# A change to a kernel

A Trainium2 kernel in Tile. Each change is traced through the code before it is run; then its result is given, and at the end why.

## The inputs

From the reference program:

~~~python
D_MODEL = 1024
BATCH = 1
SEQ = 1024
DEPTH = 4
N_MIXERS = 4
EPS = 1e-6
CONV_WIDTH = 1024
CONV_K = 3
FOX_HEADS = 8
FOX_HEAD_DIM = 128
FOX_WIDTH = FOX_HEADS * FOX_HEAD_DIM
Q_BLOCK = 128
GDN_HEADS = 8
GDN_HEAD_DIM = 128
GDN_WIDTH = GDN_HEADS * GDN_HEAD_DIM
GDN_CONV_K = 4
GDN_CHUNK = 64
SWA_HEADS = 16
SWA_KV_HEADS = 4
SWA_GROUP = SWA_HEADS // SWA_KV_HEADS
SWA_HEAD_DIM = 64
SWA_WIDTH = SWA_HEADS * SWA_HEAD_DIM
SWA_KV_WIDTH = SWA_KV_HEADS * SWA_HEAD_DIM
WINDOW = 128
ROPE_THETA = 10000.0
N_CONV_LAYERS = (DEPTH + 3) // 4
N_FOX_LAYERS = (DEPTH + 2) // 4
N_GDN_LAYERS = (DEPTH + 1) // 4
N_SWA_LAYERS = DEPTH // 4
kernel_name = "hybrid_interleaved_mixers"
_drawn_inputs = setup_inputs
def setup_inputs(seed: int = 0) -> dict:
    key = jax.random.key(seed)
    ks = jax.random.split(key, 24)
    f32 = jnp.float32
    D = D_MODEL
    def lin(k, shape):
        return jax.random.normal(k, shape, f32) * (shape[-2] ** -0.5)
    x = jax.random.normal(ks[0], (BATCH, SEQ, D), f32)
    offset = jax.random.randint(ks[1], (BATCH, 1), 0, 1024, dtype=jnp.int32)
    positions = offset + jnp.arange(SEQ, dtype=jnp.int32)[None, :]
    norm_w = 1.0 + 0.1 * jax.random.normal(ks[2], (DEPTH, D), f32)
    final_norm_w = 1.0 + 0.1 * jax.random.normal(ks[3], (D,), f32)
    conv_w_in = lin(ks[4], (N_CONV_LAYERS, D, 4 * CONV_WIDTH))
    conv_w_conv = jax.random.normal(ks[5], (N_CONV_LAYERS, CONV_K, CONV_WIDTH), f32) * (CONV_K ** -0.5)
    conv_w_out = lin(ks[6], (N_CONV_LAYERS, CONV_WIDTH, D))
    fox_w_in = lin(ks[7], (N_FOX_LAYERS, D, 4 * FOX_WIDTH + FOX_HEADS))
    fox_b_f = jax.random.uniform(ks[8], (N_FOX_LAYERS, FOX_HEADS), f32, 1.0, 5.0)
    fox_w_out = lin(ks[9], (N_FOX_LAYERS, FOX_WIDTH, D))
    gdn_w_in = lin(ks[10], (N_GDN_LAYERS, D, 4 * GDN_WIDTH + 2 * GDN_HEADS))
    gdn_w_conv = jax.random.normal(ks[11], (N_GDN_LAYERS, GDN_CONV_K, 3 * GDN_WIDTH), f32) * (GDN_CONV_K ** -0.5)
    gdn_a_log = jnp.log(jax.random.uniform(ks[12], (N_GDN_LAYERS, GDN_HEADS), f32, 1.0, 16.0))
    dt = jnp.exp(jax.random.uniform(ks[13], (N_GDN_LAYERS, GDN_HEADS), f32, math.log(1e-3), math.log(1e-1)))
    gdn_dt_bias = dt + jnp.log(-jnp.expm1(-dt))
    gdn_norm_w = 1.0 + 0.1 * jax.random.normal(ks[14], (N_GDN_LAYERS, GDN_HEAD_DIM), f32)
    gdn_w_out = lin(ks[15], (N_GDN_LAYERS, GDN_WIDTH, D))
    swa_w_in = lin(ks[16], (N_SWA_LAYERS, D, 2 * SWA_WIDTH + 2 * SWA_KV_WIDTH))
    swa_sinks = 0.5 * jax.random.normal(ks[17], (N_SWA_LAYERS, SWA_HEADS), f32)
    swa_w_out = lin(ks[18], (N_SWA_LAYERS, SWA_WIDTH, D))
    return {"x": x, "positions": positions, "norm_w": norm_w, "final_norm_w": final_norm_w,
            "conv_w_in": conv_w_in, "conv_w_conv": conv_w_conv, "conv_w_out": conv_w_out,
            "fox_w_in": fox_w_in, "fox_b_f": fox_b_f, "fox_w_out": fox_w_out,
            "gdn_w_in": gdn_w_in, "gdn_w_conv": gdn_w_conv, "gdn_a_log": gdn_a_log, "gdn_dt_bias": gdn_dt_bias,
            "gdn_norm_w": gdn_norm_w, "gdn_w_out": gdn_w_out,
            "swa_w_in": swa_w_in, "swa_sinks": swa_sinks, "swa_w_out": swa_w_out}
def setup_inputs(seed=0):
    import zlib
    import numpy as np
    out = dict(_drawn_inputs(seed))
    spreads = {}
    factors = {'swa_sinks': 22.402}
    for name, (base, spread) in spreads.items():
        noise = np.random.default_rng([zlib.crc32(name.encode()), seed]).standard_normal(out[name].shape)
        drawn = base * np.exp(spread * noise) if base else spread * noise
        out[name] = __import__('jax').numpy.asarray(drawn.astype(out[name].dtype))
    for name, factor in factors.items():
        out[name] = (out[name] * factor).astype(out[name].dtype)
    return out
~~~

## The kernel

This version passes the check below. Parts that the changes do not touch are left out, as marked.

~~~python
import itertools
import math
from contextlib import ExitStack
import numpy as np
import concourse.bass as bass
import concourse.tile as tile
from concourse import bass_utils, mybir
from concourse.masks import make_identity
from concourse._compat import with_exitstack
F32 = mybir.dt.float32
F32R = mybir.dt.float32r
I32 = mybir.dt.int32
# ... lines 13 to 17 left out
P = 128
D = 1024
S = 1024
NC_ = D // P
NH = 2
HT = S // NH
# ... lines 24 to 26 left out
NB = 3
# ... lines 28 to 36 left out
class Core:
    def __init__(self, ctx, tc, a):
# ... lines 39 to 46 left out
        self.small = ec(tc.tile_pool(name="small", bufs=2))
        self.ps = ec(tc.tile_pool(name="ps", bufs=1, space=PSUM))
        self.dram = ec(tc.tile_pool(name="dram", bufs=1, space=DRAM))
# ... lines 50 to 93 left out
    def psum(self, tag, bufs=None):
# ... lines 95 to 130 left out
    def mixtures(self, p, layer):
# ... lines 132 to 138 left out
        def keep(m, t, hi, lo):
            nc.scalar.copy(hi, t)
            nc.vector.tensor_tensor(lo, t, hi.bitcast(F32), op=ALU.subtract)
            self.mix[m].append((hi, lo))
# ... lines 143 to 145 left out
        for i in range(4):
            t = first_half(i, self.tmp("xr" if i % 2 else "hf", 2))
            nc.vector.tensor_tensor(t, self.last[i], t, op=ALU.subtract)
            m0.append(t)
# ... lines 150 to 160 left out
        for i in range(4):
            m2.append(self.tmp("xr" if i % 2 else "hf", 2))
# ... lines 163 to 227 left out
    def tmp(self, name, bufs=1):
# ... lines 229 to 249 left out
    def rms_rows(self, rs):
        nc = self.nc
        dg = self.tmp("hf", 2).rearrange("p (b k) -> p b k", k=P)
        nc.vector.tensor_tensor(
            dg, self.ident[:, :].unsqueeze(1).broadcast_to([P, 4, P]),
            rs[:, 0:4].unsqueeze(2).broadcast_to([P, 4, P]), op=ALU.mult)
# ... lines 256 to 268 left out
    def start(self, layer, wsrc, st):
        nc = self.nc
        x = self.a["x"]
        E = mybir.EngineType
        scratch = itertools.cycle(("t", "e", "e", "e"))
        bufs = {"t": 2, "e": EB}
        xb, raws = [], []
        for b in range(8):
            xb.append(st.tile([P, D], F32, name="xb", bufs=8))
# ... lines 278 to 283 left out
            for i in {3: (0, 1, 2), 7: (3,)}.get(b, ()) if wsrc else ():
                raws.append(self.raw_wk(wsrc[i // 2][i % 2 * 512:(i % 2 + 1) * 512, :], P))
# ... lines 286 to 306 left out
        with self.tc.manual_schedule(engines={E.PE, E.Activation, E.DVE}):
            for half in range(NH):
                ssqs.append(self.small.tile([P, 4, 2], F32, name="ssq"))
# ... lines 310 to 326 left out
            self.pre.append([self.split_w(raw, P) for raw in raws[2:3]])
            for half in range(NH):
                lows = []
                for c in range(NC_ + 1):
                    if c < NC_:
# ... lines 332 to 342 left out
                        lows.append((c, hf))
                    if c:
                        e, hf = lows.pop(0)
# ... lines 346 to 352 left out
                    if half == 0 and c == 7:
                        rb = self.rms_rows(rs)
                        self.rb.append(rb)
# ... lines 356 to 361 left out
    def out_half(self, half, wload, nxt):
# ... lines 363 to 367 left out
        for fo in range(0 if half else 3):
            w = wload(fo)
            early.append((w, (yield from self.proj_steps(w, half, cs=range(NC_ - 1)))))
        if early:
            yield 0
        for fo in range(NC_):
            xr = self.tmp("xr", 2)
            nc.sync.dma_start(out=xr, in_=self.xd[fo][half])
            if early:
                w, ps = early.pop(0)
# ... lines 378 to 406 left out
    def out_last(self, wload):
# ... lines 408 to 411 left out
        for qr in range(2):
# ... lines 413 to 416 left out
            for i, fo in enumerate(order):
# ... lines 418 to 423 left out
                if ends:
                    ends.pop(0)()
# ... lines 426 to 437 left out
            ends.append(lambda acc=acc, rs=rs: rs.append(self.stats(acc, 2)))
            ends.append(lambda bs=bs, rs=rs: self.rows_late(ots, 1, bs, 0, rs[0]))
# ... lines 440 to 472 left out
def layer_conv(k, out):
# ... lines 474 to 476 left out
    with k.tc.tile_pool(name="cv", bufs=2) as p:
# ... lines 478 to 505 left out
        for f in range(2):
            w = {}
            for n, off in (("c", 1), ("v", 2), ("b", 0), ("z", 3)):
                c0 = off * 1024 + f * P
                w[n] = k.pre.pop(0) if k.pre else k.load_w(w_in[:, c0:c0 + P])
            u, ts = new_u(), []
            for h in range(2):
# ... lines 513 to 516 left out
                ts.append(t)
# ... lines 518 to 529 left out
        with k.tc.manual_schedule(engines={mybir.EngineType.PE}):
# ... lines 531 to 534 left out
            for n, (f, q) in enumerate(quads):
# ... lines 536 to 542 left out
                def operands():
                    if ready:
                        yield ready.pop(0)
# ... lines 546 to 588 left out
def layer_fox(k, out):
# ... lines 590 to 593 left out
    with k.tc.tile_pool(name="fx", bufs=1) as p:
# ... lines 595 to 608 left out
        def wvalues(hd):
            w = []
            c0 = 2048 + hd * P
            for j in range(4):
# ... lines 613 to 626 left out
                w.append((hi, lo))
# ... lines 628 to 657 left out
        def gates():
            nc.vector.tensor_tensor(fl, fl, bf.unsqueeze(1).broadcast_to([P, 8, 8]), op=ALU.add)
# ... lines 660 to 675 left out
        for hd in range(8):
            if hd == 0:
                ks, qs = ks0, qs0
                wv = wvalues(0)
                ks.append(finish(keys(wk_, 1)))
                qs.append(finish(queries(wq, 1)))
# ... lines 682 to 688 left out
            nc.sync.dma_start(out=c_b, in_=cd[hd:hd + 1, :].broadcast_to([P, S]))
            c_m = p.tile([P, 8, P], F32, name="c_m", bufs=1)
            nc.gpsimd.tensor_tensor(c_m, c_b.rearrange("p (b k) -> p b k", k=P),
                                    k.cmask.unsqueeze(1).broadcast_to([P, 8, P]), op=ALU.add)
# ... lines 693 to 701 left out
            for j in range(4):
                pq = []
                for i in (2 * j, 2 * j + 1):
                    pq.append(fox_probs(k, p, i, qs, ks, c_b, c_m))
                ov = k.psum("ov")
                qw = 2 * P
                for kk in range(j + 1):
# ... lines 709 to 712 left out
                    for kb in (2 * kk, 2 * kk + 1):
# ... lines 714 to 720 left out
                        offs.append((kb, off, at - off))
# ... lines 722 to 736 left out
def fox_probs(k, p, i, qs, ks, c_b, c_m):
# ... lines 738 to 747 left out
    for k0 in range(0, n, HT):
# ... lines 749 to 766 left out
        out.append((lg, w))
# ... lines 768 to 806 left out
def layer_swa(k, out):
    nc = k.nc
    w_in = k.a["swa_w_in"][0]
    with k.tc.tile_pool(name="sw", bufs=1) as p:
# ... lines 811 to 854 left out
        def split_keys(m, h):
            a = ka.pop(h)
# ... lines 857 to 866 left out
        def queries(w, g, h):
# ... lines 868 to 870 left out
            for u in range(2):
                q = p.tile([P, HT], F32R, name="qst", bufs=4)
                src = slice(u * 64, u * 64 + 64)
                hs = slice(odd * 64, odd * 64 + 64)
                ls = slice(64 - odd * 64, 128 - odd * 64)
                nc.scalar.copy(q[hs, :], a[src, :])
                if u == odd:
                    hsrc = q[hs, :]
# ... lines 879 to 883 left out
                pair.append(q)
# ... lines 885 to 916 left out
        for j in range(4):
# ... lines 918 to 923 left out
            wv.append((hi, lo))
# ... lines 925 to 929 left out
        with k.tc.manual_schedule(engines={mybir.EngineType.PE}):
            blks = {}
            def stage(n):
                if n in blks and next(blks[n], None) == "end":
                    del blks[n]
# ... lines 935 to 946 left out
            for n in range(64 + 4):
# ... lines 948 to 954 left out
                for s in range(3):
                    stage(n - (0, 2, 3)[s])
# ... lines 957 to 960 left out
                    if s == 2:
                        stage(n - 4)
# ... lines 963 to 975 left out
def swa_block(k, p, g, i, q, kk, vv, sk, band):
# ... lines 977 to 985 left out
    for kb in kbs:
        if runs and runs[-1][0] == kb // 4:
            runs[-1][2] += P
        else:
            runs.append([kb // 4, (kb % 4) * P, P])
# ... lines 991 to 999 left out
        hd = 2 * g + u
# ... lines 1001 to 1006 left out
    nc.gpsimd.tensor_tensor(lg[:, :, :n], lg[:, :, :n], st[:, 2, :].unsqueeze(2).broadcast_to([P, 2, n]), op=ALU.mult)
# ... lines 1008 to 1031 left out
class Gdn:
    def __init__(self, k, p):
# ... lines 1034 to 1037 left out
        self.kT_d, self.kd_d, self.E_d = dt("gkT"), dt("gkd"), dt("gE")
# ... lines 1039 to 1043 left out
    def gate_setup(self):
# ... lines 1045 to 1055 left out
        self.g_d, self.eg_d = (k.dram.tile([8, S], F32, name=n) for n in ("g_d", "eg_d"))
# ... lines 1057 to 1060 left out
    def gates(self):
# ... lines 1062 to 1064 left out
        for h in range(NH):
            ps = yield from k.proj_steps(self.wg, h, 16)
            lg.append(p.tile([P, HT], F32, name="cv", bufs=2)[0:16])
# ... lines 1068 to 1074 left out
        x, e, wt, q, eg = (tmp[:, i] for i in range(5))
        par = lambda i: pc[:, i, :].unsqueeze(2).broadcast_to([P, 8, 8])
# ... lines 1077 to 1098 left out
        nc.scalar.activation(flat(eg), ps[:, 0:64], AF.Exp)
# ... lines 1100 to 1102 left out
        nc.vector.scalar_tensor_tensor(cols[:, 2], beta, -1.0, eg, op0=ALU.mult, op1=ALU.mult)
        yield None
        for i, src in enumerate((G, eg)):
            nc.tensor.transpose(ps[0:64, 128 + i * P:128 + (i + 1) * P], flat(src), k.ident)
        for i, dst in enumerate((self.g_d, self.eg_d)):
# ... lines 1108 to 1113 left out
    def colb(self, q, hd, h):
        return self.col(q, hd, h).unsqueeze(2).broadcast_to([P, 4, P])
    def conv(self, w, grp, h, name, bufs):
        return finish(self.conv_steps(w, grp, h, name, bufs))
    def conv_steps(self, w, grp, h, name, bufs, cut=False):
# ... lines 1119 to 1154 left out
    def decay(self, hd, h):
        p, nc = self.p, self.nc
        b4 = lambda t: t.rearrange("p (c d) -> p c d", d=P)
        hs = slice(h * HT, (h + 1) * HT)
        E = p.tile([P, HT], F32, name="TT", bufs=NB)
        nc.sync.dma_start(out=E, in_=self.g_d[hd:hd + 1, hs].broadcast_to([P, HT]))
        yield
        nc.gpsimd.affine_select(out=b4(E), in_=b4(E), pattern=[[0, 4], [1, P]], compare_op=ALU.is_ge,
                                fill=-1e30, base=0, channel_multiplier=-1)
        yield
        for c in range(4):
            cs = slice(c * P, (c + 1) * P)
            nc.scalar.activation(E[:, cs], E[:, cs], AF.Exp, bias=self.col(1, hd, h)[:, c:c + 1])
        self.E[hd, h] = E
        yield
    def keys(self, hd, h, w):
        k, p, nc = self.k, self.p, self.nc
        b4 = lambda t: t.rearrange("p (c d) -> p c d", d=P)
        kr = yield from self.conv_steps(w, 8 + hd, h, "kT", NB, cut=True)
        yield
        nc.sync.dma_start(out=self.kT_d[hd][h], in_=kr)
        yield
        pt = self.to_tokens(kr)
        rk = self.sumsq(pt, "rk")
        nc.vector.tensor_scalar(rk, rk, EPS, None, op0=ALU.add)
        nc.gpsimd.tensor_tensor(rk, rk, k.mhalf[:, 0:4], op=ALU.pow)
        kq = p.tile([P, 4, 4], F32, name="kq", bufs=3)
        nc.vector.tensor_tensor(kq, self.cols[:, :, hd, h * 4:(h + 1) * 4],
                                rk.unsqueeze(1).broadcast_to([P, 4, 4]), op=ALU.mult)
        yield
        kd = p.tile([P, 4, P], F32, name="vb", bufs=2)
        for c in range(4):
            nc.scalar.mul(kd[:, c, :], pt[:, c, :], kq[:, 3, c:c + 1])
        nc.sync.dma_start(out=self.kd_d[hd][h], in_=kd)
        nc.gpsimd.tensor_copy(self.kg[:, hd * 2 + h, :], kq[:, 2, :])
        E = self.E.pop((hd, h))
        nc.gpsimd.tensor_tensor(b4(E), b4(E), rk.unsqueeze(2).broadcast_to([P, 4, P]), op=ALU.mult)
        nc.sync.dma_start(out=self.E_d[hd][h], in_=E)
        yield
        pb = k.psum("ov")
        nc.tensor.transpose(pb[0:4, 0:P], kq[:, 0, :], k.ident)
        row = p.tile([P, P], F32, name="sn", bufs=3)[0:4]
        nc.scalar.copy(row, pb[0:4, 0:P])
        nc.sync.dma_start(out=self.br_d[hd][h].rearrange("o (c t) -> (o c) t", t=P), in_=row)
        yield
        br = p.tile([P, HT], F32, name="qT", bufs=2)
        nc.sync.dma_start(out=br, in_=self.br_d[hd][h].broadcast_to([P, HT]))
        yield
        nc.gpsimd.tensor_tensor(br, br, E, op=ALU.mult)
        yield
        pa = k.psum("sc", 2)
        for c in range(4):
            cs = slice(c * P, (c + 1) * P)
            nc.tensor.matmul(pa[:, cs], kr[:, cs], kr[:, cs], start=True, stop=True)
        LT = p.tile([P, HT], F32, name="LT", bufs=3)
        nc.vector.tensor_tensor(LT, pa, br, op=ALU.mult)
        nc.sync.dma_start(out=self.chunks(self.LT_d[hd][h]), in_=LT.rearrange("p (c i) -> p c i", i=P))
        yield
        self.blocks(hd, h)
        yield
    def chunks(self, t):
        return bass.AP(tensor=t.tensor, offset=t.offset, ap=[[P, P], [P * 129, 4], [1, P]])
    def blocks(self, hd, h):
        if hd % 4 == 0 and h == 0:
            self.U = self.p.tile([P, 32, 32], F32, name="sU", bufs=2)
        at = (hd % 4) * 32 + h * 16
        src = self.LT_d[hd][h]
        diag = bass.AP(tensor=src.tensor, offset=src.offset, ap=[[32 * 129, 16], [P, 32], [1, 32]])
        self.nc.sync.dma_start(out=self.U[at:at + 16], in_=diag)
    def solve(self, b, U):
        p, nc = self.p, self.nc
        T = p.tile([P, 32, 32], F32, name="sT")
        nc.vector.memset(T, 0.0)
        nc.vector.memset(T.rearrange("p a b -> p (a b)")[:, 0:1024:33], 1.0)
        pr = p.tile([P, HT], F32, name="sp")
        for i in range(1, 32):
            step = HT // i
            for n0 in range(0, i, step):
                n1 = min(i, n0 + step)
                n = n1 - n0
                m = i - n0
                v = pr[:, :n * m].rearrange("p (n j) -> p n j", j=m)
                nc.vector.tensor_tensor(v, T[:, n0:i, n0:n1].rearrange("p j n -> p n j"),
                                        U[:, n0:i, i].unsqueeze(1).broadcast_to([P, n, m]), op=ALU.mult)
                yield
                nc.vector.tensor_reduce(T[:, i, n0:n1], v, axis=AX.X, op=ALU.add, negate=True)
            yield
        nc.sync.dma_start(out=self.T_d[b][0], in_=T)
        nc.vector.tensor_copy(U, T.rearrange("p i n -> p n i"))
# ... lines 1244 to 1250 stand in the diff
                break
    def loads(self, hd, h):
        k, p, nc = self.k, self.p, self.nc
        LT = p.tile([P, HT], F32, name="LT", bufs=3)
        nc.sync.dma_start(out=LT.rearrange("p (c i) -> p c i", i=P), in_=self.chunks(self.LT_d[hd][h]))
        TT = p.tile([P, 4, P], F32, name="TT", bufs=NB)
        nc.gpsimd.memset(TT, 0.0)
        T1 = p.tile([P, 4, 64], F32, name="T1", bufs=1)
        nc.gpsimd.memset(T1, 0.0)
        base = (hd % 4) * 32 + h * 16
        for q in range(4):
            qs = slice(32 * q, 32 * q + 32)
            src = [self.T_d[hd // 4][t][base:base + 16, :].rearrange("(c q) (r n) -> q r c n", q=4, n=32)[q] for t in range(2)]
            nc.sync.dma_start(out=TT[qs, :, qs], in_=src[1])
            if q < 3:
                nc.sync.dma_start(out=T1[qs, :, 32:64] if q == 1 else T1[qs, :, 0:32], in_=src[0])
        kT = p.tile([P, HT], F32, name="kT", bufs=NB)
        nc.sync.dma_start(out=kT, in_=self.kT_d[hd][h])
        return LT, TT, T1, kT
    def merge(self, LT, TT, T1):
        k, p, nc = self.k, self.p, self.nc
        LT = LT.rearrange("p (c i) -> p c i", i=P)
        ps = k.psum("pj")
        v32 = lambda a, rows: ps[rows, a:a + 128].rearrange("p (c n) -> p c n", n=32)
        fst = [slice(64 * q, 64 * q + 32) for q in range(2)]
        snd = [slice(64 * q + 32, 64 * q + 64) for q in range(2)]
        Q = p.tile([P, 4, 32], F32, name="Q", bufs=1)
        for q in range(2):
            for c in range(4):
                nc.tensor.matmul(v32(0, snd[q])[:, c, :], LT[fst[q], c, snd[q]], T1[fst[q], c, 0:32], start=True, stop=True)
        for q in range(2):
            nc.vector.tensor_scalar(Q[snd[q]], v32(0, snd[q]), -1.0, None, op0=ALU.mult)
        yield 16
        for c in range(4):
            nc.tensor.matmul(v32(128, snd[0])[:, c, :], TT[snd[0], c, snd[0]], Q[snd[0], c, :], start=True, stop=True)
        for q in range(2):
            for c in range(4):
                nc.tensor.matmul(v32(128, fst[q])[:, c, :], Q[snd[q], c, :], TT[snd[q], c, snd[q]], start=True, stop=True)
        nc.scalar.copy(T1[snd[0], :, 0:32], v32(128, snd[0]))
        for q in range(2):
            nc.scalar.copy(TT[fst[q], :, snd[q]], v32(128, fst[q]))
        yield 40
        lo, up = slice(0, 64), slice(64, 128)
        v64 = lambda rows: ps[rows, 256:512].rearrange("p (c n) -> p c n", n=64)
        for c in range(4):
            nc.tensor.matmul(v64(up)[:, c, :], LT[lo, c, up], T1[lo, c, :], start=True, stop=True)
        Q6 = p.tile([P, 4, 64], F32, name="Q6", bufs=1)
        nc.vector.tensor_scalar(Q6[up], v64(up), -1.0, None, op0=ALU.mult)
        yield 18
        for c in range(4):
            nc.tensor.matmul(v64(lo)[:, c, :], Q6[up, c, :], TT[up, c, up], start=True, stop=True)
        nc.scalar.copy(TT[lo, :, up], v64(lo))
        yield 44
    def wload(self, j, hd):
        if hd < 8:
            self.w[j] = self.k.load_w(self.w_in[:, j * 1024 + hd * P:j * 1024 + (hd + 1) * P])
    def prepare(self, hd, h):
# ... lines 1308 to 1317 stand in the diff
            while True:
                try:
                    yield next(steps)
                except StopIteration as e:
                    return e.value
                n += 1
                if n == vals:
                    yield from self.values()
# ... lines 1326 to 1331 stand in the diff
        if not first:
# ... lines 1333 to 1338 stand in the diff
        if nxt < 16:
            self.ahead.append(self.loads(nxt // 2, nxt % 2))
        sq = self.sumsq(self.to_tokens(q), "sq")
        nc.vector.tensor_scalar(sq, sq, EPS * 128.0, EPS * EPS * 128.0, op0=ALU.mult, op1=ALU.add)
        yield 43
        pq = k.psum("tr")
        for c in range(4):
            cs = slice(c * P, (c + 1) * P)
            nc.tensor.matmul(pq[:, cs], kT[:, cs], q[:, cs], start=True, stop=True)
            if c % 2:
                yield 43
        QK = p.tile([P, HT], F32, name="QK", bufs=2)
        nc.vector.tensor_tensor(QK, pq, E, op=ALU.mult)
        nc.gpsimd.tensor_tensor(q, q, eg, op=ALU.mult)
        self.vals.append((v, hd, h))
        self.prep[hd, h] = [kT, TT, q, sq, QK]
    def values(self):
        for v, hd, h in self.vals:
            vb = self.p.tile([P, 4, P], F32, name="vb", bufs=2)
            self.nc.vector.tensor_tensor(vb, self.to_tokens(v), self.colb(0, hd, h), op=ALU.mult)
            self.prep[hd, h].append(vb)
            yield 43
        self.vals = []
    def kd_load(self, n):
        if n < 64:
            kd = self.p.tile([P, P], F32, name="kd", bufs=3)
            self.nc.sync.dma_start(out=kd, in_=self.kd_d[n // 8][n // 4 % 2][:, (n % 4) * P:(n % 4 + 1) * P])
            self.kds.append(kd)
    def scan(self, hd, h):
        k, p, nc = self.k, self.p, self.nc
        kT, TT, qd, sq, QK, vb = self.prep.pop((hd, h))
        st = self.st if h else None
        so = p.tile([P, 4], F32, name="so", bufs=2)
        late = []
        for c in range(4):
            cs = slice(c * P, (c + 1) * P)
            n = h * 4 + c
            self.kd_load(hd * 8 + n + 2)
            kd = self.kds.pop(0)
            ps = k.psum("sc", 2)
            if st is None:
                r = vb[:, c, :]
            else:
                nc.tensor.matmul(ps[:, 0:P], kT[:, cs], st, start=True, stop=True)
                r = p.tile([P, P], F32, name="r", bufs=2)
                nc.vector.scalar_tensor_tensor(r, ps[:, 0:P], self.kg[:, hd * 2 + h, c:c + 1], vb[:, c, :],
                                               op0=ALU.mult, op1=ALU.add)
            yield MORE[0]
            nc.tensor.matmul(ps[:, P:2 * P], TT[:, c, :], r, start=True, stop=True)
            vn = p.tile([P, P], F32, name="vn", bufs=3)
            ins = nc.vector.tensor_copy(vn, ps[:, P:2 * P])
            with k.tc.issue_after(ins.ins):
                self.advance(1, 1)
            yield MORE[1]
            sn = None
            if n < 7:
                nc.tensor.matmul(ps[:, 2 * P:3 * P], kd, vn, start=True, stop=True)
                sn = p.tile([P, P], F32, name="sn", bufs=3)
                if st is None:
                    ins = nc.vector.tensor_copy(sn, ps[:, 2 * P:3 * P])
                else:
                    ins = nc.vector.scalar_tensor_tensor(sn, st, self.egl[:, hd, n:n + 1],
                                                         ps[:, 2 * P:3 * P], op0=ALU.mult, op1=ALU.add)
                with k.tc.issue_after(ins.ins):
                    self.advance(1, 1)
            late.append((c, st, vn))
            if c == 0:
                if self.tail:
                    yield from self.tail()
                ov = k.psum("ov")
            else:
                for e, s0, v0 in late:
                    es = slice(e * P, (e + 1) * P)
                    if s0 is not None:
                        nc.tensor.matmul(ov[:, es], qd[:, es], s0, start=True, stop=False)
                    nc.tensor.matmul(ov[:, es], QK[:, es], v0, start=(s0 is None), stop=True)
                for e, _, _ in late:
                    es = slice(e * P, (e + 1) * P)
                    jk = p.tile([P, P], F32, name="jk", bufs=1)
                    k.mark = nc.scalar.activation(jk, ov[:, es], AF.Square, accum_out=so[:, e:e + 1])
                late = []
            st = sn
            yield MORE[2]
        self.st = st
        nc.vector.scalar_tensor_tensor(so, so, 1.0 / 128.0, sq, op0=ALU.mult, op1=ALU.add)
        nc.gpsimd.tensor_tensor(so, so, k.mhalf[:, 0:4], op=ALU.pow)
        os_ = p.tile([P, 4, P], F32, name="os", bufs=1)
        nc.vector.tensor_tensor(os_, ov.rearrange("p (c d) -> p c d", d=P), so.unsqueeze(2).broadcast_to([P, 4, P]),
                                op=ALU.mult)
        def tail():
            pt = self.to_tokens(os_.rearrange("p c d -> p (c d)"))
            y = k.Y[hd][h]
            nc.vector.scalar_tensor_tensor(y, pt.rearrange("p c d -> p (c d)"), self.won, y, op0=ALU.mult, op1=ALU.mult)
            if hd == 7:
                k.split_y(7, h)
            yield
        self.tail = tail
# ... lines 1436 to 1442 stand in the diff
    with k.tc.tile_pool(name="gd", bufs=1) as p:
        g = Gdn(k, p)
        g.E = {}
        g.prep, g.kds, g.ahead, g.w, g.vals, g.tail, g.sol = {}, [], [], {}, [], None, {}
        run = lambda it: [None for _ in it]
        zs = {}
        none = iter(())
        def zraw(c, j):
            raw = p.tile([P, 4, P], F32, name="LT", bufs=3) if j else p.tile([P, 4, P], F32, name="os")
            k.nc.sync.dma_start(out=raw, in_=g.w_in[j * 512:(j + 1) * 512, 3 * 1024 + c * P:3 * 1024 + (c + 1) * P]
                                .rearrange("(c p) n -> p c n", p=P))
            return raw
        def zsplit(c, raw):
            hi = p.tile([P, 4, P], F32R, name="cv", bufs=2)
            lo = p.tile([P, 4, P], F32R, name="QK", bufs=2)
            k.nc.scalar.copy(hi, raw)
            k.nc.gpsimd.tensor_tensor(lo, raw, hi.bitcast(F32), op=ALU.subtract)
            zs.setdefault(c, []).append((hi, lo))
        raws = []
        def gate(c, h):
            load = h and c < 7
            if load:
                raws.append(zraw(c + 1, 1))
            for i, u in enumerate(k.gate2_steps(zs[c], c, h)):
                if i == 0 and not h and 0 < c < 7:
                    raws.append(zraw(c + 1, 0))
                if load and i % 4 == 3:
                    zsplit(c + 1, raws.pop(0))
                yield u
        for c in range(2):
            zs[c] = k.load_w(g.w_in[:, 3 * 1024 + c * P:3 * 1024 + (c + 1) * P])
        yield from gate(0, 0)
        half = gate(1, 0)
        for _ in range(BEFORE_STATS + BEFORE_NORM + AFTER_NORM - 8):
            yield next(half)
        g.gate_setup()
        E_ = mybir.EngineType
        def take(it, n=1):
            for _ in range(n):
                next(it, None)
        stages = {}
        def stage(n, count=1):
            take(stages.get(n, none), count)
        with k.tc.manual_schedule(engines={E_.PE}):
            other = k.gate2_steps(zs[0], 0, 1)
            for _ in range(8):
                take(half, 1)
                take(other, 1)
            take(half, 1)
            take(other, 1)
            gts = g.gates()
            take(gts, 17)
            zfill = itertools.chain(gate(1, 1), *(gate(c, h) for c in range(2, 8) for h in range(NH)))
            g.wload(1, 0)
            fill = itertools.chain(*(g.prepare(i // 2, i % 2) for i in range(16)),
                                   itertools.islice(out, 6), g.values(), out)
            stages[0] = g.keys(0, 0, g.w[1])
            stage(0, 5)
            take(gts)
            stage(0, 4)
            take(zfill, 10)
            take(gts)
            take(zfill, 3)
            take(gts)
            stage(0)
            late = g.decay(0, 0)
# ... lines 1509 to 1539 stand in the diff
                solve()
                take(zfill if n < 17 else fill, ZF if n < 10 else ZL - ZL // 2 if n < 17 else 5)
# ... lines 1542 to 1558 stand in the diff
                    step(n)
            step(16)
            g.ahead.append(g.loads(0, 0))
# ... lines 1562 to 1568 stand in the diff
            for i in range(16):
                while len(g.prep.get((i // 2, i % 2), ())) < 6:
                    next(fill)
                for j, extra in enumerate(g.scan(i // 2, i % 2)):
                    if i == 14 and j < 7:
                        k.split_y(j, 0)
                    quota = FILL // HOPS + (extra or 0)
                    while done < quota:
                        c = next(fill)
                        done += c
                        if c == 0:
                            assert i == 15 and j > 3
                    done -= quota
            for _ in range(3):
                next(out)
            run(g.tail())
            with k.tc.issue_after(k.mark.ins):
                for c in range(7):
                    k.split_y(c, 1)
    yield
W_OUT = {0: "conv_w_out", 1: "fox_w_out", 2: "gdn_w_out", 3: "swa_w_out"}
LAYERS = {0: layer_conv, 1: layer_fox, 2: layer_gdn, 3: layer_swa}
@with_exitstack
def hybrid(ctx, tc, layers, *aps):
    a = dict(zip(_INS + ["rope_cols", "out"], aps))
    k = Core(ctx, tc, a)
    if layers[0] != 0:
        with tc.tile_pool(name="st", bufs=1) as p:
            k.start(layers[0], None, p)
            for c in range(NC_):
                k.residual(c)
    if 3 in layers and 0 not in layers:
        with tc.tile_pool(name="rt", bufs=1) as p:
            rope_tables(k, p)
    outs, body = [], []
    for i, l in enumerate(layers):
        last = i == len(layers) - 1
        wload = lambda fo, keep=None, eng=None, l=l: k.load_w(a[W_OUT[l]][0, :, fo * P:(fo + 1) * P], eng=eng, keep=keep)
        nxt = None if last else layers[i + 1]
        outs.append([k.out_half(0, wload, nxt), k.out_last(wload) if last else k.out_half(1, wload, nxt)])
        body.append(LAYERS[l](k, outs[i][0]))
    for i, (first, second) in enumerate(outs):
        finish(body[i])
        if i == len(layers) - 1:
            k.fin = ctx.enter_context(tc.tile_pool(name="fin", bufs=1))
            body.append(iter(()))
        with tc.manual_schedule(engines={mybir.EngineType.PE}):
            for steps, other in ((first, second), (second, body[i + 1])):
                for c in steps:
                    for _ in range(-c):
                        next(other, None)
_INS = ["x", "positions", "norm_w", "final_norm_w", "conv_w_in", "conv_w_conv", "conv_w_out",
        "fox_w_in", "fox_b_f", "fox_w_out", "gdn_w_in", "gdn_w_conv", "gdn_a_log", "gdn_dt_bias",
        "gdn_norm_w", "gdn_w_out", "swa_w_in", "swa_sinks", "swa_w_out"]
_OUTS = [((1, S, D), "float32")]
ALL = (0, 1, 2, 3)
def rope_cols():
    half = 32
    f = 10000.0 ** (-np.arange(half) / half)
    sg = np.concatenate([-2.0 * np.ones(half), 2.0 * np.ones(half)])
    return np.ascontiguousarray(np.stack([np.tile(f, 4), np.tile(sg, 2)], 1).astype(np.float32))
def kernel(**inputs):
    import concourse.bacc as _bacc
    from concourse.bass_utils import run_bass_kernel_spmd as _run
    nc = _bacc.Bacc("TRN2", target_bir_lowering=False, num_devices=1)
    arrays, args = {}, []
    for name in _INS:
        arr = np.ascontiguousarray(inputs[name])
        arrays[f"in_{name}_dram"] = arr
        args.append(nc.dram_tensor(f"in_{name}_dram", arr.shape, mybir.dt.from_np(arr.dtype), kind="ExternalInput").ap())
    cols = rope_cols()
    arrays["rope_cols_dram"] = cols
    args.append(nc.dram_tensor("rope_cols_dram", cols.shape, F32, kind="ExternalInput").ap())
    for i, (shape, dtype) in enumerate(_OUTS):
        args.append(nc.dram_tensor(f"out_{i}_dram", shape, mybir.dt.from_np(np.dtype(dtype)), kind="ExternalOutput").ap())
    with tile.TileContext(nc, schedule_with_timeline_sim=True) as tc:
        hybrid(tc, ALL, *args)
    r = _run(nc, [arrays], core_ids=[0])
    return r.results[0]["out_0_dram"]
~~~

## The check

Each version is built for the chip and then run in the instruction-level simulator with its race detector on. The run must end, and the outputs must be finite and agree with the reference within bounds. A version can fail by a data race, a semaphore race, a deadlock, NaN or inf, wrong values, a read of memory that it has not written, or a refusal by the build. The simulator fills memory that was never written with NaN and refuses most reads of bytes that still belong to an earlier tile. Tile gives a tile its slot at its first write; tiles of one tag take their slots in the order in which the code first writes them, while other ready work may be reordered; a deadlock over slots is found when the kernel is built.

## Change 1, to the kernel above

~~~diff
--- before.py
+++ after.py
@@ -1244,7 +1244,7 @@
         nc.sync.dma_start(out=self.T_d[b][1], in_=U)
         yield
     def advance(self, b, n):
-        if b not in self.sol:
+        if n and b not in self.sol:
             self.sol[b] = self.solve(b, self.U)
         for _ in range(n):
             if next(self.sol[b], 0) == 0:
@@ -1308,10 +1308,12 @@
         k, p, nc = self.k, self.p, self.nc
         hs = slice(h * HT, (h + 1) * HT)
         LT, TT, T1, kT = self.ahead.pop(0)
-        E = p.tile([P, HT], F32, name="LT", bufs=3)
-        nc.sync.dma_start(out=E, in_=self.E_d[hd][h])
-        eg = p.tile([P, HT], F32, name="LT", bufs=3)
-        nc.sync.dma_start(out=eg, in_=self.eg_d[hd:hd + 1, hs].broadcast_to([P, HT]))
+        def decays():
+            E = p.tile([P, HT], F32, name="LT", bufs=3)
+            nc.sync.dma_start(out=E, in_=self.E_d[hd][h])
+            eg = p.tile([P, HT], F32, name="LT", bufs=3)
+            nc.sync.dma_start(out=eg, in_=self.eg_d[hd:hd + 1, hs].broadcast_to([P, HT]))
+            return E, eg
         mg = self.merge(LT, TT, T1)
         def mixed(steps, vals, every):
             n = 0
@@ -1326,6 +1328,8 @@
                 if every and n % every == 0:
                     yield from itertools.islice(mg, 1)
         first = hd == 0
+        if not first:
+            E, eg = decays()
         q = yield from mixed(self.conv_steps(self.w[0], hd, h, "qT", 2), LAG, 0 if first else 2)
         if h:
             self.wload(0, hd + 1)
@@ -1333,6 +1337,8 @@
             yield from mg
         v = yield from mixed(self.conv_steps(self.w[2], 16 + hd, h, "cv", 2), 0, 2)
         yield from mg
+        if first:
+            E, eg = decays()
         if h:
             self.wload(2, hd + 1)
         nxt = hd * 2 + h + 1
@@ -1436,7 +1442,7 @@
 FILL = 1300
 HOPS = 13
 ZF, ZL = 3, 8
-ROWS = {10: (4, 4, 4), 11: (4, 4, 4), 12: (4, 4, 4), 13: (4, 3, 3), 14: (4, 3, 3), 15: (3, 3, 3), 16: (99,)}
+ROWS = {10: (0, 6, 6), 11: (4, 4, 4), 12: (4, 4, 4), 13: (4, 3, 3), 14: (4, 3, 3), 15: (3, 3, 3), 16: (99,)}
 LAG = 5
 MORE = (25, 0, -25)
 def layer_gdn(k, out):
@@ -1509,31 +1515,31 @@
             take(late)
             def step(n):
                 hd, h = n // 2, n % 2
-                dec = decs.pop(0)
+                dec = g.decay(hd, h) if n < 16 else none
                 if n < 16:
                     cur = stages[n] = g.keys(hd, h, g.w[1])
                 else:
                     cur = zfill if n == 16 else fill
                 rows = list(ROWS.get(n, ()))
                 solve = lambda: rows and g.advance(0, rows.pop(0))
-                stage(n - 3)
                 if n < 15 and h:
                     wraw = kraw.pop(0)
                     g.w[1] = [k.split_w(r, P) for r in wraw]
-                if n > 1:
-                    take(dec)
                 take(cur, 2)
+                stage(n - 3)
+                take(dec)
+                take(cur, 3)
+                stage(n - 3)
                 stage(n - 2)
-                take(cur, 3)
-                stage(n - 2)
-                stage(n - 3)
                 solve()
                 if n in ROWS:
                     take(zfill, ZL // 2)
                 take(cur, 4 if n < 16 else 3)
+                stage(n - 3)
+                stage(n - 2)
                 if n == 1:
                     take(late, 2)
-                    take(dec)
+                take(dec)
                 stage(n - 1, 2)
                 if n < 14 and not h:
                     kraw.append([k.raw_wk(g.w_in[j * 512:(j + 1) * 512, 1024 + (hd + 1) * P:1024 + (hd + 2) * P], P) for j in range(2)])
@@ -1542,17 +1548,12 @@
                 take(dec)
                 if n < 16:
                     take(cur)
-                stage(n - 2)
                 stage(n - 1)
-                decs.append(g.decay((n + 1) // 2, (n + 1) % 2) if n < 15 else none)
-                take(decs[0])
                 solve()
                 if n == 14:
                     g.wload(0, 0)
                 if n == 15:
                     g.wload(2, 0)
-            decs = [g.decay(0, 1)]
-            take(decs[0])
             kraw = [[k.raw_wk(g.w_in[j * 512:(j + 1) * 512, 1024 + P:1024 + 2 * P], P) for j in range(2)]]
             with k.tc.manual_schedule(engines={E_.Activation, E_.Pool}):
                 for n in range(1, 16):
@@ -1562,7 +1563,7 @@
             for j in range(2):
                 g.kd_load(j)
             step(17)
-            stage(15, 2)
+            stage(15, 3)
             take(zfill, 30)
             g.advance(1, 24)
             done = 0
~~~

### Trace

1. The hunks, in order.
   - `advance`: the generator is created only when `n` is nonzero.
   - `prepare`: the E/eg loads (tag "LT", 3 slots) move into `decays()`. For hd>0 it is called before the q convolution, for hd=0 after the merge.
   - `ROWS[10]`: (4,4,4) becomes (0,6,6).
   - `step`: `g.decay` (tag "TT", NB=3) is created and fully run inside its own step. The calls to `stage(n-3)` and `stage(n-2)` move, which touches tags "TT", "kT", "LT", "qT", "kq" and PSUM "sc", "ov", "tr".
   - `decs` and its preload go away.
   - After step 17, `stage(15, 2)` becomes `stage(15, 3)`.

2. Calls per keys generator.
   - Old: step n takes 2+3+4+1=10 of its own. Step n+1 gives 3, step n+2 gives 3, step n+3 gives 2: total 18.
   - New: 10, 3, 2, 3: total 18.
   - Stage 0 has 5+4+1=10 calls before the loop, then 3, 2, 3.
   - Stage 14: 10, 3, 2 (step 16), 3 (step 17).
   - Stage 15: 10, 3 (step 16), 2 (step 17 as n-2), then `stage(15, 3)`: 18.
   No generator is cut short relative to before.

3. Which work falls on which call. With C yields inside `conv_steps`, the later segments run on C+1 (end of conv), C+2 (kT_d store), C+3 (rk, kq), C+4 (kd, E), C+5 (pb), C+6 (br load), C+7 (br*E), C+8 (pa, LT), C+9 (`blocks`). The body of `conv_steps` is left out. The old 18 calls had to reach `blocks`, so C is at most 9. In the old order stage 8 had reached call 15 before the first solve of step 10, which binds `self.U` for batch 0. Since that code gives right values, C+9 exceeds 15, so C is 7, 8 or 9. The tightest case is C=9: E work on 13, pb 14, br load 15, br*E 16, LT 17, `blocks` 18.

4. Does the batch 0 solver bind a complete and correct U? In new step 10, stage 7 (n-3) runs calls 16 and 17 before the first `solve()`. There `rows.pop(0)` is 0, so `if n and b not in self.sol` is false and `range(0)` never touches `self.sol[0]`. Call 18, the `blocks` DMA into U[112:128], runs after `take(cur, 4 ...)`, ahead of the second `solve()`, which creates `solve(0, self.U)`. Stage 8 has run only calls 14 and 15 by then, below its `blocks` call, so `self.U` is still batch 0's tile. Stage 8 replaces it in step 11, and the generator keeps its own argument. With "sU" bufs=2 both fit. Bound correctly and fully written.

5. Is the batch 0 solve finished before its reads? Rows 1 to 22 have one chunk (512//22=23) and rows 23 to 31 have two: 22*2+9*3+1=72 yields. Steps 10 to 15 give 12+12+12+10+10+9=65, as before (0+6+6=12). Step 16 gives 99, which stores T_d[0] before `g.loads(0, 0)`. Steps 10 to 15 are as stated; batch 1 is created by `g.advance(1, 24)`, after stage 15's eighteenth call.

6. Does decay finish before keys pops `self.E`? Decay has three working calls: load, affine_select, exps with `self.E[hd, h] = E`. Step n has three `take(dec)` calls: after the first `stage(n - 3)`, before `stage(n - 1, 2)`, and before `take(cur)`. So E(n) exists at the end of step n, and the pop is on call 11 to 13, in step n+1. In step 1, `take(late, 2)` completes E(0,0) before stage 0 reaches call 11. At n=16 and 17 `dec` is `none`. The row g_d is written in gates, whose takes precede the loop. Present on every trip.

7. "TT" slots.
   - Order: E0 (late), E1 in step 1, E2 in step 2, E3 in step 3. E3 needs E0's slot. E0's last read is `tensor_tensor(br, br, E...)` on call 16 at the latest, which is the first `stage(n - 3)` of step 3, just before `take(dec)` issues E3's DMA.
   - Step 9: E9 follows E6's call 16. Step 15: E15 follows E12's.
   - `loads(0, 0)` after step 16 needs E13's slot, and stage 13 ran call 16 in step 16. E14 and E15 hold the other two.
   Each release stands before the reuse in code order, so the in-order ACT, Pool and PE queues meet no cycle here.

8. "kT" slots: `kr` is last read by the `pa` matmuls, call 17 at the latest. Old code ran that before any of `cur`'s calls; new code runs it after `take(cur, 2)` and `take(cur, 3)`. Does kr(n) get its first write within five calls, while kr(n-3), kr(n-2), kr(n-1) hold the three slots? The deciding line is in the omitted `conv_steps`. What is printed: the projection runs over NC_=8 input chunks, and `take(gts, 17)` fits two halves of about eight yields each. The convolved result would then be written about call 9, after call 17 of stage n-3. Nothing printed shows an earlier write. It stays an open but small risk of deadlock. For `loads(0, 0)`, kr13 is released in step 16.

9. "qT", 2 slots: br(n-3) is last read on call 17 in step n, and br(n-2) is loaded on call 15 later in that step, so one is live. In step 17, q(0) may join br(14); br(15) is loaded only after br(14)'s last read, and br(15) ends in `stage(15, 3)` ahead of prepare(0,1). Two at most.

10. "kq" (3) is written on call 12 and last read on call 14, which in the next step comes before the next tile's call 12. The "tr" result `pt` spans calls 12 and 13, both on `stage(n - 1)`; a `stage(n-2)` between them is removed. "ov" for pb is written and copied in one segment. "sc" is consumed by the LT multiply in the same segment.

11. `prepare` and "LT".
   - For hd=0: LT0 from loads, then stage 14's LT and stage 15's LT, each freed by its store. Step 17 takes 2+3+3+5=13 items of fill, so the merge is not finished there and E/eg come later.
   - After the last `yield from mg`, LT0 is free. E, eg and the next loads' LT then fill three slots.
   - `q = ...` and the convolution of v never read E or eg; their first reads are `tensor_tensor(QK, pq, E...)` and `tensor_tensor(q, q, eg...)`, after `decays()` on both branches.
   - For prepare(0,1), E0/eg0 are read out before its own loads.
   - For hd≥1, the ahead LT plus E and eg make three, as before.
   E_d and eg_d are stored long before. zraw's single LT meets less pressure than earlier.

12. Legality: no new operand or engine is introduced, and no tile grows. The moved pieces are the same operations. Accesses remain ordered by tile tracking.

13. Weighing. The riskiest new access is the batch 0 bind of `self.U`; it is closed by `if n and b not in self.sol` with the leading 0 in `ROWS[10]`, which puts the bind after stage 7's last call. The later kr release rests on omitted lines, with the printed counts in its favour. The forecast is a pass, with slot deadlock as the leftover possibility.

Verdict before the run: it passes the check (chance of passing: 88 in 100).

### Result

The version passed the check. It also gave the right result on a Trainium2 chip.

## Why change 1 passed

A near version read memory that it had not written, or went out of bounds:

~~~text
RuntimeError: Attempt to read data for sbuf tensor sU_10283 (id: 1648) accessed memory that's potentially conflicting with
  - vhi_7860 (line 639, id: 1270)
~~~

From that version to this one:

~~~diff
--- before.py
+++ after.py
@@ -1245,5 +1245,5 @@
         yield
     def advance(self, b, n):
-        if b not in self.sol:
+        if n and b not in self.sol:
             self.sol[b] = self.solve(b, self.U)
         for _ in range(n):
@@ -1443,5 +1443,5 @@
 HOPS = 13
 ZF, ZL = 3, 8
-ROWS = {10: (4, 4, 4), 11: (4, 4, 4), 12: (4, 4, 4), 13: (4, 3, 3), 14: (4, 3, 3), 15: (3, 3, 3), 16: (99,)}
+ROWS = {10: (0, 6, 6), 11: (4, 4, 4), 12: (4, 4, 4), 13: (4, 3, 3), 14: (4, 3, 3), 15: (3, 3, 3), 16: (99,)}
 LAG = 5
 MORE = (25, 0, -25)
~~~

The easiest break is the first read of batch 0's `sU` tile. `solve` runs `nc.vector.tensor_tensor(v, ..., U[:, n0:i, i]...)` over all 128 partitions. Stage 7 fills `self.U[112:128]` through `blocks`. In the new `step`, stage 7 has had 10+3+2 calls before step 10, then two more before the first `solve()`. Its third call there, the eighteenth overall, comes after that `solve()` and before the second.

The near version still had `10: (4, 4, 4)`, so the first `solve()` emitted four solver items, the first of them reading U, before that DMA stood in the code. The message is a read of `sU_10283` meeting bytes of `vhi_7860`, an older tile; the unfilled part is likely partitions 112 to 127. In `(0, 6, 6)` the leading 0 emits nothing, and the rule, from code and message together, is that the filling DMA must precede the reader in emitted order. The total stays 12. The other edit, `if n and`, is inert here: a generator created early runs no body, and at that point `self.U` is already batch 0's tile, since stage 8 replaces it only in step 11. The 0 alone without the guard was not run.

The trace in hindsight. The forecast was right. Step 4 decided it: calls 16 and 17, then the first `solve()`, then call 18, then the second. Step 13 is false where it calls "the batch 0 bind of `self.U`" the riskiest access, and it wrongly credits `if n and b not in self.sol` beside the leading 0. The bind reads nothing, and an earlier bind would take the same tile; the leading 0 alone delays the read. Step 3's range "C is 7, 8 or 9" holds, and the near failure points to 9, likely, since `blocks` must then be call 18. Step 8 rested on the omitted `conv_steps` and a guess of "about call 9"; the successful build settles its slot deadlock doubt. Recounts of 18 calls, 72 yields, 65 items and 13 fill items hold.

To carry over. When generator stages are reordered, count each stage's calls up to the first consumer that reads a tile filled in parts, and check that the last part's DMA is emitted before that read. Separate creating a generator from its first `next`, which is where the read is emitted.
